# Transformer block: windowed attention, gated convolution and product-key experts

A Trainium2 kernel in Tile, and a series of changes to it. Each change is traced through the code, then its result is given.

The kernel walks four groups of two 128-token blocks: TensorE projects weight chunks against transposed inputs, each operand split into a high and a low F32R part, and with ScalarE and VectorE it does rotary attention over the current and previous block, a gated convolution and the first layer norm. For every block VectorE then picks the top 16 product keys per head, in the generator `chosen` that `project` advances one or two steps at a time. For the five blocks of `DENSE`, `gates_of_all` turns the picks into one-hot tiles in the `hot` slots, multiplies them into dense gates and stores these to `gd`. The second phase runs all experts densely over those blocks, while the three blocks of `ROWS` gather expert rows by indirect DMA on the GpSimd queue. Pool slots and the dependencies that the framework tracks order every writer and reader.

## The inputs

The reference program's inputs, by name, type and shape:

~~~text
x: float32 [1, 1024, 1024]
positions: int32 [1, 1024]
w_in: float32 [1, 1024, 2304]
b_in: float32 [1, 2304]
attn_sinks: float32 [1, 8]
conv_w: float32 [1, 3, 512]
w_out: float32 [1, 1024, 1024]
b_out: float32 [1, 1024]
ln1_g: float32 [1, 1024]
ln1_b: float32 [1, 1024]
w_pq: float32 [1, 1024, 2048]
sub_keys1: float32 [1, 128, 128]
sub_keys2: float32 [1, 128, 128]
u_experts: float32 [1, 16384, 1024]
v_experts: float32 [1, 16384, 1024]
ln2_g: float32 [1, 1024]
ln2_b: float32 [1, 1024]
~~~

## The kernel

This version passes the check below.

~~~python
import math
from contextlib import ExitStack
import numpy as np
import concourse.bacc as bacc
import concourse.bass as bass
import concourse.tile as tile
from concourse import mybir
from concourse.bass_utils import run_bass_kernel_spmd
from concourse.masks import make_identity
from concourse._compat import with_exitstack
F32 = mybir.dt.float32
F32R = mybir.dt.float32r
F16 = mybir.dt.float16
BF16 = mybir.dt.bfloat16
I32 = mybir.dt.int32
U32 = mybir.dt.uint32
AF = mybir.ActivationFunctionType
ALU = mybir.AluOpType
AX = mybir.AxisListType
PS = bass.MemoryType.PSUM
DR = bass.MemoryType.DRAM
P = 128
T = 1024
D = 1024
NJ = D // P
NB = T // P
HD = 64
NQH = 8
NH = 8
TOPK = 16
ROT = 16
ALPHA = 2.0 ** 0.25
EPS = 1e-5
NEG = -1.0e30
LOW = -3.0e38
MAGIC = 12582912.0
INV_FREQ = [float(np.float32(500000.0 ** (-i / ROT))) for i in range(0, ROT, 2)]
GROUPS = [[0, 1], [2, 3], [4, 5], [6, 7]]
DENSE = [0, 1, 2, 3, 4]
ROWS = [5, 6, 7]
D0 = DENSE[0]
ND = len(DENSE)
TD = ND * P
HALVES = [256, TD - 256] if TD > 512 else [TD]
NMAX = max(len(g) for g in GROUPS) * P
NC = 128
QUAD = 4
TG = 32
OT = 8
HB = 64
GSCALE = 2.0 ** 15
NGATHER = 4
TK = 6
ORDER = (0, 1)
AHEAD = 8
NW = 5
WIDTH = [TOPK // (a + 1) for a in range(TOPK)]
START = [sum(WIDTH[:a]) for a in range(TOPK)]
NCAND = sum(WIDTH)
def _pieces(value, bits, count):
    out = []
    for i in range(count - 1):
        m, e = math.frexp(value)
        p = math.ldexp(math.floor(m * 2 ** bits), e - bits)
        out.append(p)
        value -= p
    out.append(float(np.float32(value)))
    return out
@with_exitstack
def block_kernel(ctx: ExitStack, tc: tile.TileContext, d, out):
    nc = tc.nc
    act = nc.scalar.activation
    V = nc.vector
    G = nc.gpsimd
    const = ctx.enter_context(tc.tile_pool(name="const", bufs=1))
    dram = ctx.enter_context(tc.tile_pool(name="dram", bufs=1, space=DR))
    keep = ctx.enter_context(tc.tile_pool(name="keep", bufs=1))
    h1d = dram.tile([NB, P, D], F32, name="h1d")
    hTd = dram.tile([2, P, NJ, TD], F32, name="hTd")
    gd = dram.tile([TD // TG, P, NC, TG], F32, name="gd")
    ident = const.tile([P, P], F32, name="ident")
    make_identity(nc, ident)
    idx, gw, e12 = {}, {}, {}
    def layer_norm(o, src, par, small, sums=None):
        s = small.tile([P, 8], F32, name="lnst", bufs=2)
        junk = small.tile([P, D], F16, name="junk")
        if sums is None:
            act(junk, src, AF.Copy, accum_out=s[:, 0:1])
        else:
            V.tensor_reduce(s[:, 0:1], sums, axis=AX.X, op=ALU.add)
        V.tensor_scalar(s[:, 1:2], s[:, 0:1], -1.0 / D, None, op0=ALU.mult)
        act(junk, src, AF.Square, bias=s[:, 1:2], accum_out=s[:, 2:3])
        V.tensor_scalar(s[:, 3:4], s[:, 2:3], 1.0 / D, EPS, op0=ALU.mult, op1=ALU.add)
        act(s[:, 4:5], s[:, 3:4], AF.Sqrt)
        V.reciprocal(s[:, 5:6], s[:, 4:5])
        V.tensor_tensor(s[:, 6:7], s[:, 5:6], s[:, 5:6], op=ALU.mult)
        V.tensor_tensor(s[:, 6:7], s[:, 6:7], s[:, 3:4], op=ALU.mult)
        V.tensor_scalar(s[:, 6:7], s[:, 6:7], -0.5, 1.5, op0=ALU.mult, op1=ALU.add)
        V.tensor_tensor(s[:, 5:6], s[:, 5:6], s[:, 6:7], op=ALU.mult)
        V.scalar_tensor_tensor(o, src, s[:, 1:2], par[0], op0=ALU.add, op1=ALU.mult)
        V.scalar_tensor_tensor(o, o, s[:, 5:6], par[1], op0=ALU.mult, op1=ALU.add)
    def split(dh, dl, src, eng=nc.vector):
        act(dh, src, AF.Copy)
        eng.tensor_tensor(dl, src, dh.bitcast(F32), op=ALU.subtract)
    ln2d = d["lnp"].rearrange("(o a) e -> o a e", o=1)
    tk = ctx.enter_context(tc.tile_pool(name="tk", bufs=1))
    with ExitStack() as s1:
        p1 = s1.enter_context(tc.tile_pool(name="p1", bufs=1))
        gb = s1.enter_context(tc.tile_pool(name="gb", bufs=1))
        p2 = s1.enter_context(tc.tile_pool(name="p2", bufs=1))
        pk = s1.enter_context(tc.tile_pool(name="pk", bufs=2, space=PS))
        pm = s1.enter_context(tc.tile_pool(name="pm", bufs=2, space=PS))
        pt = s1.enter_context(tc.tile_pool(name="pt", bufs=2, space=PS))
        bias = p1.tile([P, 26], F32, name="bias")
        nc.sync.dma_start(bias, d["bias"])
        def topk16(vals, inds, src, scr, n):
            V.max(vals[:, 0:8], src)
            V.max_index(inds[:, 0:8], vals[:, 0:8], src)
            V.match_replace(scr[:, :n], vals[:, 0:8], src, LOW)
            V.max(vals[:, 8:16], scr[:, :n])
            V.max_index(inds[:, 8:16], vals[:, 8:16], scr[:, :n])
        def tree(m, o):
            V.tensor_tensor(m[:, :, 0:8], m[:, :, 0:8], m[:, :, 8:16], op=ALU.add)
            V.tensor_tensor(m[:, :, 0:4], m[:, :, 0:4], m[:, :, 4:8], op=ALU.add)
            V.tensor_tensor(m[:, :, 0:2], m[:, :, 0:2], m[:, :, 2:4], op=ALU.add)
            V.tensor_tensor(o, m[:, :, 0], m[:, :, 1], op=ALU.add)
        def gates_of_all(tb, e1, e2, g):
            f3 = gb.tile([P, 3, P], F32, name="f3")
            ei = gb.tile([P, P], I32, name="ei")
            V.tensor_copy(f3[:, 0], e1.rearrange("p h k -> p (h k)"))
            V.tensor_copy(ei, e2.rearrange("p h k -> p (h k)"))
            V.tensor_scalar(ei, ei, 7, None, op0=ALU.bitwise_and)
            V.tensor_copy(f3[:, 2], ei)
            V.tensor_tensor(f3[:, 1], e2.rearrange("p h k -> p (h k)"), f3[:, 2], op=ALU.subtract)
            tp = pk.tile([P, 4, P], F32, name="pk")
            for i in range(3):
                nc.tensor.transpose(tp[:, i], f3[:, i], ident)
            nc.tensor.transpose(tp[:, 3], g.rearrange("p h k -> p (h k)"), ident)
            iT = gb.tile([P, 5, P], F16, name="iT", bufs=2)
            act(iT[:, 0:3], tp[:, 0:3], AF.Copy)
            act(iT[:, 3], tp[:, 3], AF.Copy, scale=GSCALE)
            V.scalar_tensor_tensor(iT[:, 4], tp[:, 3], GSCALE, iT[:, 3], op0=ALU.mult, op1=ALU.subtract)
            def wide(o, i, n, step, t0):
                wshp = [P, n, HB // OT, OT]
                V.tensor_tensor(o.rearrange("p n (a t) -> p n a t", t=OT),
                                iT[:, i, t0:t0 + HB].rearrange("p (a t) -> p a t", t=OT)[:, None].to_broadcast(wshp),
                                keys[:, 0:n * step:step, None, :].to_broadcast(wshp), op=ALU.is_equal)
            shp = [P, P, OT]
            for t0 in range(0, P, TG):
                if t0 % HB == 0:
                    da = gb.tile([P, 16, HB], F16, name="da")
                    wide(da, 1, 16, 8, t0)
                    db = gb.tile([P, 3, 8, HB], F16, name="db")
                    wide(db[:, 0], 2, 8, 1, t0)
                    for i in (1, 2):
                        V.tensor_tensor(db[:, i], db[:, 0], iT[:, 2 + i, None, t0:t0 + HB].to_broadcast([P, 8, HB]),
                                        op=ALU.mult)
                st = [gb.tile([P, NC // 2, TG], F32, name="st", bufs=3) for _ in range(2)]
                for t1 in range(t0, t0 + TG, OT):
                    ts = slice(t1, t1 + OT)
                    td = slice(t1 % HB, t1 % HB + OT)
                    def mk(name):
                        return gb.tile(shp, F16, name=name, tag="hot", bufs=4)
                    o1, oh, ol = mk("o1"), mk("oh"), mk("ol")
                    V.tensor_tensor(o1, iT[:, 0, None, ts].to_broadcast(shp), keys, op=ALU.is_equal)
                    for o, i in ((oh, 1), (ol, 2)):
                        V.tensor_tensor(o.rearrange("p (a b) t -> p a b t", b=8),
                                        da[:, :, None, td].to_broadcast([P, 16, 8, OT]),
                                        db[:, i, None, :, td].to_broadcast([P, 16, 8, OT]), op=ALU.mult)
                    for t2 in range(0, OT, 4):
                        ps = pk.tile([P, 4, P], F32, name="pk")
                        for t in range(4):
                            nc.tensor.matmul(ps[:, t], oh[:, :, t2 + t], o1[:, :, t2 + t], start=True, stop=False)
                            nc.tensor.matmul(ps[:, t], ol[:, :, t2 + t], o1[:, :, t2 + t], start=False, stop=True)
                        tt = t1 - t0 + t2
                        for z in range(2):
                            act(st[z][:, :, tt:tt + 4].rearrange("p n t -> p t n"),
                                ps[:, :, z * 64:(z + 1) * 64], AF.Copy, scale=1.0 / GSCALE)
                    yield
                for z in range(2):
                    nc.sync.dma_start(gd[((tb - D0) * P + t0) // TG, :, z * 64:(z + 1) * 64], st[z])
        def product_keys(tb, v16, i16):
            cand = tk.tile([P, NH, NCAND], F32, name="cand")
            for a in range(8):
                w = WIDTH[a]
                V.tensor_tensor(cand[:, :, START[a]:START[a] + w], v16[:, 1, :, 0:w],
                                v16[:, 0, :, a:a + 1].to_broadcast([P, NH, w]), op=ALU.add)
            V.tensor_tensor(cand[:, :, START[8]:], v16[:, 0, :, 8:16],
                            v16[:, 1, :, 0:1].to_broadcast([P, NH, 8]), op=ALU.add)
            sc = tk.tile([P, NH, TOPK], F32, name="sc")
            pi = tk.tile([P, NH, TOPK], U32, name="pi")
            scr = tk.tile([P, P], F32, name="scr2", bufs=2)
            for h in range(NH):
                topk16(sc[:, h], pi[:, h], cand[:, h], scr, NCAND)
                if h % 2:
                    yield
            g = (keep if tb in ROWS else tk).tile([P, NH, TOPK], F32, name=f"g{tb}" if tb in ROWS else "g")
            V.tensor_tensor(g, sc, sc[:, :, 0:1].to_broadcast([P, NH, TOPK]), op=ALU.subtract)
            act(g, g, AF.Exp)
            gs = tk.tile([P, NH], F32, name="gs")
            V.tensor_reduce(gs, g, axis=AX.X, op=ALU.add)
            V.reciprocal(gs, gs)
            V.tensor_tensor(g, g, gs[:, :, None].to_broadcast([P, NH, TOPK]), op=ALU.mult)
            pf = tk.tile([P, NH, TOPK], F16, name="pf")
            V.tensor_copy(pf, pi)
            fi = tk.tile([P, 2, NH, TOPK], F16, name="fi")
            V.tensor_copy(fi, i16)
            df = tk.tile([P, 2, NH, TOPK], F16, name="df")
            V.tensor_copy(df[:, :, :, 0:1], fi[:, :, :, 0:1])
            V.tensor_tensor(df[:, :, :, 1:], fi[:, :, :, 1:], fi[:, :, :, :-1], op=ALU.subtract)
            e1 = tk.tile([P, NH, TOPK], F16, name="e1")
            e2 = tk.tile([P, NH, TOPK], F16, name="e2")
            HH = NH // 2
            for q in range(2):
                hs = slice(q * HH, (q + 1) * HH)
                shp = [P, HH, TOPK, TOPK]
                def mk(name):
                    return tk.tile(shp, F16, name=name, tag="dec", bufs=4)
                x1, x2 = mk("x1"), mk("x2")
                act(x1, df[:, 0, hs, :, None].to_broadcast(shp), AF.Copy)
                act(x2, df[:, 1, hs, :, None].to_broadcast(shp), AF.Copy)
                ge = mk("ge")
                V.tensor_tensor(ge, pf[:, hs, None, :].to_broadcast(shp), thr[:, None].to_broadcast(shp), op=ALU.is_ge)
                V.tensor_tensor(x1, x1, ge, op=ALU.mult)
                tree(x1, e1[:, hs])
                yield
                V.tensor_tensor(ge, ge, dst[:, None].to_broadcast(shp), op=ALU.mult)
                b = tk.tile([P, HH, TOPK], F16, name="b")
                tree(ge, b)
                V.tensor_tensor(b, pf[:, hs], b, op=ALU.subtract)
                yield
                g2 = mk("g2")
                V.tensor_tensor(g2, b[:, :, None, :].to_broadcast(shp), rnk[:, None].to_broadcast(shp), op=ALU.is_ge)
                V.tensor_tensor(x2, x2, g2, op=ALU.mult)
                tree(x2, e2[:, hs])
                yield
            e12[tb] = (e1, e2)
            gw[tb] = g
            if tb in ROWS:
                ef = tk.tile([P, NH, TOPK], F32, name="ef")
                V.scalar_tensor_tensor(ef, e1, 128.0, e2, op0=ALU.mult, op1=ALU.add)
                ix = keep.tile([P, NH * TOPK], I32, name=f"ix{tb}")
                V.tensor_copy(ix, ef.rearrange("p h k -> p (h k)"))
                idx[tb] = ix
            else:
                yield from gates_of_all(tb, e1, e2, g)
        NM = NMAX
        kT = p1.tile([P, 2, P + NM], F32, name="kT")
        utail = p1.tile([P, 4, 2], F32, name="utail")
        V.memset(utail, 0.0)
        vprev = None
        best = {}
        side = iter(())
        loads = []
        def weights(c):
            raw = p2.tile([P, NJ, P], F32, name="raw", tag="raw", bufs=4)
            loads.append(nc.sync.dma_start(raw, d["wall"][c]))
            wh = p2.tile([P, NJ, P], F32R, name="wh", bufs=2)
            wl = p2.tile([P, NJ, P], F32R, name="wl", bufs=2)
            split(wh, wl, raw, G)
            return wh, wl
        def project(c, mov, n, w=None):
            wh, wl = w or weights(c)
            ps = pm.tile([P, 512], F32, name="mm")
            mh, ml = mov
            for j in range(NJ):
                for i, (w, m) in enumerate(((wh, mh), (wh, ml), (wl, mh))):
                    nc.tensor.matmul(ps[:, :n], w[:, j], m[:, j, :n], start=(j == 0 and i == 0),
                                     stop=(j == NJ - 1 and i == 2))
            next(side, None)
            if c % 3:
                next(side, None)
            return ps
        def spans(gi):
            blocks = GROUPS[gi]
            return blocks, len(blocks), len(blocks) * P, blocks[0] * P
        def rows_in(gi):
            blocks, nb, n, t0 = spans(gi)
            first = weights(0)
            xh = p2.tile([P, NJ, NM], F32R, name="xh", tag="T", bufs=4)
            xl = p2.tile([P, NJ, NM], F32R, name="xl", tag="T", bufs=4)
            for j in range(0, NJ, 2):
                raw = p2.tile([P, 2, NM], F32, name="rawx", tag="raw", bufs=4)
                nc.sync.dma_start(raw[:, :, :n], d["xT"][:, j:j + 2, t0:t0 + n])
                split(xh[:, j:j + 2, :n], xl[:, j:j + 2, :n], raw[:, :, :n])
            qkv = p1.tile([P, nb, 768], F32, name="qkv", tag="qkv")
            for c in range(6):
                ps = project(c, (xh, xl), n, None if c else first)
                cT = p2.tile([P, NM], F32, name="cT", bufs=2)
                act(cT[:, :n], ps[:, :n], AF.Identity, bias=bias[:, c:c + 1])
                tp = pt.tile([P, 4, P], F32, name="tp")
                for b in range(nb):
                    nc.tensor.transpose(tp[:, b], cT[:, b * P:(b + 1) * P], ident)
                act(qkv[:, :, c * P:(c + 1) * P], tp[:, :nb], AF.Copy)
            return xh, xl, qkv
        def scores(gi, b, qkv):
            tb = GROUPS[gi][b]
            if b == 0 and gi:
                last = P * len(GROUPS[gi - 1])
                V.tensor_copy(kT[:, :, 0:P], kT[:, :, last:last + P])
            qk = qkv[:, b, 0:640].rearrange("p (h e) -> p h e", e=HD)
            ra = p1.tile([P, 10, ROT], F32, name="ra", bufs=2)
            rb = p1.tile([P, 10, ROT], F32, name="rb", bufs=2)
            V.tensor_tensor(ra, qk[:, :, 0:ROT], cs[:, tb:tb + 1].to_broadcast([P, 10, ROT]), op=ALU.mult)
            V.tensor_tensor(rb, qk[:, :, 0:ROT], sn[:, tb:tb + 1].to_broadcast([P, 10, ROT]), op=ALU.mult)
            V.tensor_tensor(qk[:, :, 0:8], ra[:, :, 0:8], rb[:, :, 8:16], op=ALU.subtract)
            V.tensor_tensor(qk[:, :, 8:16], ra[:, :, 8:16], rb[:, :, 0:8], op=ALU.add)
            kd = p1.tile([P, 2, 2, HD], F32, name="kd", bufs=2)
            V.tensor_copy(kd, qk[:, 8:10, None].to_broadcast([P, 2, 2, HD]))
            vn = p1.tile([P, P], F32, name="vn", bufs=3)
            V.tensor_copy(vn, qkv[:, b, 640:768])
            tp = pt.tile([P, 4, P], F32, name="tp")
            for c in range(4):
                nc.tensor.transpose(tp[:, c], qkv[:, b, c * P:(c + 1) * P], ident)
            qT = p1.tile([P, 4, P], F32, name="qT")
            act(qT, tp, AF.Copy, scale=HD ** -0.5)
            tp = pt.tile([P, 4, P], F32, name="tp")
            for c in range(2):
                nc.tensor.transpose(tp[:, c], kd[:, c].rearrange("p a e -> p (a e)"), ident)
            act(kT[:, :, (b + 1) * P:(b + 2) * P], tp[:, 0:2], AF.Copy)
            first = tb == 0
            k0 = P if first else 0
            nk = 2 * P - k0
            nm = p1.tile([P, NQH], F32, name="nm", bufs=2)
            den = p1.tile([P, NQH], F32, name="den", bufs=2)
            S = []
            for hp in range(2):
                s = p1.tile([P, 4, nk], F32, name="S", tag="t4k", bufs=TK)
                sp = [pm.tile([P, 2, 256], F32, name=f"sp{z}", tag="sp", bufs=2) for z in range(2)]
                for z in range(2):
                    nc.tensor.matmul(sp[z][:, :, :nk], identb, maskb[:, None, k0:].to_broadcast([P, 2, nk]),
                                     start=True, stop=False)
                for hh in range(2):
                    pr = 2 * hp + hh
                    for z in range(2):
                        zs = slice(z * HD, (z + 1) * HD)
                        nc.tensor.matmul(sp[z][:, hh, :nk], qT[zs, pr], kT[zs, pr // 2, b * P + k0:(b + 2) * P],
                                         start=False, stop=(hh == 1))
                h0 = 4 * hp
                for z in range(2):
                    V.tensor_reduce(nm[:, h0 + z:h0 + 4:2], sp[z][:, :, :nk], axis=AX.X, op=ALU.max, negate=True)
                V.tensor_tensor(nm[:, h0:h0 + 4], nm[:, h0:h0 + 4], nsinks[:, h0:h0 + 4], op=ALU.min)
                for z in range(2):
                    for hh in range(2):
                        h4 = 2 * hh + z
                        act(s[:, h4], sp[z][:, hh, :nk], AF.Exp, bias=nm[:, h0 + h4:h0 + h4 + 1],
                            accum_out=den[:, h0 + h4:h0 + h4 + 1])
                S.append(s)
            se = p1.tile([P, NQH], F32, name="se", bufs=2)
            V.tensor_tensor(se, sinks, nm, op=ALU.add)
            act(se, se, AF.Exp)
            V.tensor_tensor(den, den, se, op=ALU.add)
            V.reciprocal(den, den)
            return S, den, vn, k0, nk
        def values(b, y, S, den, vn, k0, nk):
            nonlocal vprev
            yh, yl = y
            po = pm.tile([P, NQH, HD], F32, name="po", tag="sp", bufs=2)
            for hp in range(2):
                pT = p1.tile([P, 4, nk], F32, name="pT", tag="t4k", bufs=TK)
                for hh in range(2):
                    tp = pt.tile([P, 2, nk], F32, name="tp")
                    for z in range(2):
                        for kk in range(0, nk, P):
                            nc.tensor.transpose(tp[:, z, kk:kk + P], S[hp][:, 2 * hh + z, kk:kk + P], ident)
                    act(pT[:, 2 * hh:2 * hh + 2], tp, AF.Copy)
                for h4 in range(4):
                    h = 4 * hp + h4
                    vs = slice((h // 4) * HD, (h // 4 + 1) * HD)
                    for kk in range(0, nk, P):
                        vt = vn if kk == nk - P else vprev
                        nc.tensor.matmul(po[:, h], pT[:, h4, kk:kk + P], vt[:, vs],
                                         start=(kk == 0), stop=(kk == nk - P))
            vprev = vn
            ya = p1.tile([P, NQH, HD], F32, name="ya")
            V.tensor_tensor(ya, po, den[:, :, None].to_broadcast([P, NQH, HD]), op=ALU.mult)
            tp = pt.tile([P, 4, P], F32, name="tp")
            for c in range(4):
                nc.tensor.transpose(tp[:, c], ya[:, 2 * c:2 * c + 2].rearrange("p a e -> p (a e)"), ident)
            split(yh[:, 0:4, b * P:(b + 1) * P], yl[:, 0:4, b * P:(b + 1) * P], tp)
        def conv(gi, c, x, y):
            blocks, nb, n, t0 = spans(gi)
            xh, xl = x
            yh, yl = y
            pc = project(10 + c, (xh, xl), n)
            gc = p2.tile([P, NM], F32, name="cT", bufs=2)
            act(gc[:, :n], pc[:, :n], AF.Identity, bias=bias[:, 10 + c:11 + c])
            px = project(14 + c, (xh, xl), n)
            u = p1.tile([P, NM + 2], F32, name="u")
            V.tensor_copy(u[:, 0:2], utail[:, c])
            V.scalar_tensor_tensor(u[:, 2:n + 2], px[:, :n], bias[:, 14 + c:15 + c], gc[:, :n],
                                   op0=ALU.add, op1=ALU.mult)
            V.tensor_copy(utail[:, c], u[:, n:n + 2])
            cv = p1.tile([P, NM], F32, name="cv")
            act(cv[:, :n], u[:, 0:n], AF.Copy, scale=convw[:, c, 0:1])
            for t in (1, 2):
                V.scalar_tensor_tensor(cv[:, :n], u[:, t:t + n], convw[:, c, t:t + 1], cv[:, :n],
                                       op0=ALU.mult, op1=ALU.add)
            pg = project(6 + c, (xh, xl), n)
            V.scalar_tensor_tensor(cv[:, :n], pg[:, :n], bias[:, 6 + c:7 + c], cv[:, :n],
                                   op0=ALU.add, op1=ALU.mult)
            split(yh[:, 4 + c, :n], yl[:, 4 + c, :n], cv[:, :n])
        def mixed(gi, y):
            blocks, nb, n, t0 = spans(gi)
            yh, yl = y
            r = p1.tile([P, nb, D], F32, name="r", tag="r")
            rsum = p1.tile([P, nb, 8], F32, name="rsum", bufs=2)
            with tc.issue_after(loads[-1].ins):
                nc.sync.dma_start(r, d["x"][t0:t0 + n].rearrange("(b p) e -> p b e", p=P))
            for c in range(8):
                ps = project(18 + c, (yh, yl), n)
                mT = p2.tile([P, NM], F32, name="cT", bufs=2)
                act(mT[:, :n], ps[:, :n], AF.Identity, bias=bias[:, 18 + c:19 + c])
                tp = pt.tile([P, 4, P], F32, name="tp")
                for b in range(nb):
                    nc.tensor.transpose(tp[:, b], mT[:, b * P:(b + 1) * P], ident)
                for b in range(nb):
                    rc = r[:, b, c * P:(c + 1) * P]
                    V.scalar_tensor_tensor(rc, rc, ALPHA, tp[:, b], op0=ALU.mult, op1=ALU.add,
                                           accum_out=rsum[:, b, c:c + 1])
            return r, rsum
        def normed(gi, r, rsum):
            blocks, nb, n, t0 = spans(gi)
            hh_ = p2.tile([P, NJ, NM], F32R, name="hh", tag="T", bufs=4)
            hl_ = p2.tile([P, NJ, NM], F32R, name="hl", tag="T", bufs=4)
            for b, tb in enumerate(blocks):
                layer_norm(r[:, b], r[:, b], (ln1[:, 0], ln1[:, 1]), p1, rsum[:, b])
                nc.sync.dma_start(h1d[tb], r[:, b])
                for q in range(2):
                    tp = pt.tile([P, 4, P], F32, name="tp")
                    for j in range(4):
                        nc.tensor.transpose(tp[:, j], r[:, b, (4 * q + j) * P:(4 * q + j + 1) * P], ident)
                    split(hh_[:, 4 * q:4 * q + 4, b * P:(b + 1) * P], hl_[:, 4 * q:4 * q + 4, b * P:(b + 1) * P], tp)
            lo, hi = [f(t for t in blocks if t in DENSE) if any(t in DENSE for t in blocks) else None
                      for f in (min, max)]
            if lo is not None:
                dsl = slice((lo - D0) * P, (hi + 1 - D0) * P)
                ssl = slice((lo - blocks[0]) * P, (hi + 1 - blocks[0]) * P)
                nc.sync.dma_start(hTd[0, :, :, dsl], hh_[:, :, ssl].bitcast(F32))
                nc.sync.dma_start(hTd[1, :, :, dsl], hl_[:, :, ssl].bitcast(F32))
            return hh_, hl_
        def keys_of(gi, h):
            blocks, nb, n, t0 = spans(gi)
            hh_, hl_ = h
            v16 = [tk.tile([P, 2, NH, TOPK], F32, name="v16", bufs=4) for b in range(nb)]
            i16 = [tk.tile([P, 2, NH, TOPK], U32, name="i16", bufs=4) for b in range(nb)]
            for c in range(16):
                ps = project(26 + c, (hh_, hl_), n)
                qq = p2.tile([P, NM], F32, name="cT", bufs=2)
                act(qq[:, :n], ps[:, :n], AF.Copy)
                sp = pt.tile([P, 4, P], F32, name="tp")
                for b in range(nb):
                    nc.tensor.matmul(sp[:, b], qq[:, b * P:(b + 1) * P], skT[:, c % 2], start=True, stop=True)
                for b in range(nb):
                    scr = tk.tile([P, P], F32, name="scr", bufs=2)
                    topk16(v16[b][:, c % 2, c // 2], i16[b][:, c % 2, c // 2], sp[:, b], scr, P)
            for b, tb in enumerate(blocks):
                best[tb] = (v16[b], i16[b])
        def chosen(gi):
            for tb in sorted(GROUPS[gi], key=lambda t: t in ROWS):
                yield from product_keys(tb, *best[tb])
        xin = rows_in(0)
        skT = const.tile([P, 2, P], F32, name="skT")
        nc.sync.dma_start(skT, d["skT"].rearrange("s p n -> p s n"))
        mask = p1.tile([P, 2 * P], F32, name="mask")
        G.memset(mask, 0.0)
        G.affine_select(out=mask, in_=mask, pattern=[[1, 2 * P]], compare_op=ALU.is_gt, fill=NEG,
                        base=0, channel_multiplier=-1)
        G.affine_select(out=mask, in_=mask, pattern=[[-1, 2 * P]], compare_op=ALU.is_ge, fill=NEG,
                        base=P, channel_multiplier=1)
        maskb = p1.tile([P, 2 * P], BF16, name="maskb")
        G.tensor_copy(maskb, mask)
        identb = p1.tile([P, P], BF16, name="identb")
        G.tensor_copy(identb, ident)
        convw = p1.tile([P, 4, 3], F32, name="convw")
        nc.sync.dma_start(convw, d["convw"])
        sinks = p1.tile([P, NQH], F32, name="sinks")
        nc.sync.dma_start(sinks, d["sinks"].to_broadcast([P, NQH]))
        nsinks = p1.tile([P, NQH], F32, name="nsinks")
        V.tensor_scalar(nsinks, sinks, -1.0, None, op0=ALU.mult)
        ln1 = p1.tile([P, 2, D], F32, name="ln1")
        nc.gpsimd.dma_start(ln1, d["lnp"].rearrange("(o a) e -> o a e", o=1)[:, 0:2].to_broadcast([P, 2, D]))
        thr = tk.tile([P, TOPK, TOPK], F16, name="thr")
        dst = tk.tile([P, TOPK, TOPK], F16, name="dst")
        rnk = tk.tile([P, TOPK, TOPK], F16, name="rnk")
        for r in range(TOPK):
            G.memset(thr[:, r], float(START[r]) if r else -1.0)
            G.memset(dst[:, r], float(START[r] - START[r - 1]) if r else 0.0)
            G.memset(rnk[:, r], float(r) if r else -1.0)
        keys = gb.tile([P, P, OT], F16, name="keys")
        G.iota(keys, pattern=[[1, P], [0, OT]], base=0, channel_multiplier=0,
               allow_small_or_imprecise_dtypes=True)
        cs = p1.tile([P, NB, ROT], F32, name="cs")
        sn = p1.tile([P, NB, ROT], F32, name="sn")
        posi = p1.tile([P, NB], I32, name="posi")
        nc.sync.dma_start(posi, d["pos"])
        posf = p1.tile([P, NB], F32, name="posf")
        V.tensor_copy(posf, posi)
        ang = p1.tile([P, NB, 8], F32, name="ang")
        for i, f in enumerate(INV_FREQ):
            V.tensor_scalar(ang[:, :, i], posf, f, None, op0=ALU.mult)
        n = p1.tile([P, NB, 8], F32, name="n")
        for scale, bits, count in ((4096.0, 7, 4), (1.0, 11, 3)):
            full = 2.0 * math.pi * scale
            V.tensor_scalar(n, ang, float(np.float32(1.0 / full)), MAGIC, op0=ALU.mult, op1=ALU.add)
            V.tensor_scalar(n, n, MAGIC, None, op0=ALU.subtract)
            for c in _pieces(full, bits, count):
                V.scalar_tensor_tensor(ang, n, -c, ang, op0=ALU.mult, op1=ALU.add)
        lim = float(np.nextafter(np.float32(math.pi), np.float32(0)))
        V.tensor_scalar(ang, ang, lim, -lim, op0=ALU.min, op1=ALU.max)
        act(sn[:, :, 0:8], ang, AF.Sin)
        V.tensor_scalar(n, ang, float(np.float32(math.pi / 2)), float(np.float32(2 * math.pi)),
                        op0=ALU.is_gt, op1=ALU.mult)
        V.tensor_scalar(ang, ang, float(np.float32(math.pi / 2)), None, op0=ALU.add)
        V.tensor_tensor(ang, ang, n, op=ALU.subtract)
        V.tensor_scalar(ang, ang, lim, -lim, op0=ALU.min, op1=ALU.max)
        act(cs[:, :, 0:8], ang, AF.Sin)
        V.tensor_copy(sn[:, :, 8:16], sn[:, :, 0:8])
        V.tensor_copy(cs[:, :, 8:16], cs[:, :, 0:8])
        for gi, blocks in enumerate(GROUPS):
            xh, xl, qkv = xin
            y = [p2.tile([P, NJ, NM], F32R, name=f"y{z}", tag="T", bufs=4) for z in range(2)]
            a = scores(gi, 0, qkv)
            conv(gi, 0, (xh, xl), y)
            b = scores(gi, 1, qkv)
            conv(gi, 1, (xh, xl), y)
            values(0, y, *a)
            conv(gi, 2, (xh, xl), y)
            values(1, y, *b)
            conv(gi, 3, (xh, xl), y)
            r, rsum = mixed(gi, y)
            if gi + 1 < len(GROUPS):
                xin = rows_in(gi + 1)
            h = normed(gi, r, rsum)
            keys_of(gi, h)
            for _ in side:
                pass
            side = chosen(gi)
    with ExitStack() as s2:
        gp = s2.enter_context(tc.tile_pool(name="gp", bufs=1, reuse_waits="tile"))
        pd = s2.enter_context(tc.tile_pool(name="pd", bufs=6, space=PS, reuse_waits="tile"))
        pg = s2.enter_context(tc.tile_pool(name="pg", bufs=1, space=PS, reuse_waits="tile"))
        dh = s2.enter_context(tc.tile_pool(name="dh", bufs=1, reuse_waits="tile"))
        dn = s2.enter_context(tc.tile_pool(name="dn", bufs=1, reuse_waits="tile"))
        lens = HALVES
        offs = [sum(lens[:i]) for i in range(len(lens))]
        hT = [dh.tile([P, NJ, TD], F32R, name=f"hT{z}") for z in range(2)]
        for j in range(NJ):
            for z in range(2):
                with tc.issue_after(loads[j - NJ].ins), tc.high_priority():
                    nc.sync.dma_start(hT[z][:, j].bitcast(F32), hTd[z, :, j])
        accT = None
        def second_norm(tb, src):
            par = []
            for i in (2, 3):
                p = gp.tile([P, D], F32, name="ln2", tag="t4k", bufs=NGATHER)
                G.dma_start(p, ln2d[:, i:i + 1].to_broadcast([P, 1, D]).rearrange("p a e -> p (a e)"))
                par.append(p)
            o = gp.tile([P, D], F32, name="o", tag="t4k", bufs=NGATHER)
            layer_norm(o, src, par, gp)
            G.dma_start(out[tb * P:(tb + 1) * P], o)
        W = {}
        gq = {}
        def up(c):
            q = c // QUAD
            raw = dn.tile([P, NJ, P], F32, name="uraw", tag="raw", bufs=4)
            nc.sync.dma_start(raw, d["uT"][c])
            uh = dn.tile([P, NJ, P], F32R, name="uh", tag="uh", bufs=2)
            ul = dn.tile([P, NJ, P], F32R, name="ul", tag="ul", bufs=2)
            split(uh, ul, raw)
            ps = [pd.tile([P, 512], F32, name="pd") for _ in lens]
            for j in range(NJ):
                for k, (w, z) in enumerate(((uh, 0), (uh, 1), (ul, 0))):
                    for i, n in enumerate(lens):
                        nc.tensor.matmul(ps[i][:, :n], w[:, j], hT[z][:, j, offs[i]:offs[i] + n], start=(j == 0 and k == 0),
                                         stop=(j == NJ - 1 and k == 2))
            if q not in gq:
                gq[q] = dn.tile([P, TD // TG, QUAD, TG], F32, name="gq", bufs=2)
                nc.sync.dma_start(gq[q], gd[:, :, q * QUAD:(q + 1) * QUAD].rearrange("a p c t -> p a c t"))
            ge = dn.tile([P, TD], F32, name="ge", bufs=2)
            for i, n in enumerate(lens):
                act(ge[:, offs[i]:offs[i] + n], ps[i][:, :n], AF.Gelu)
            V.tensor_tensor(ge.rearrange("p (a t) -> p a t", t=TG), ge.rearrange("p (a t) -> p a t", t=TG),
                            gq[q][:, :, c % QUAD], op=ALU.mult)
            wh = dn.tile([P, TD], F32R, name="Wh", bufs=NW)
            wl = dn.tile([P, TD], F32R, name="Wl", bufs=NW)
            split(wh, wl, ge)
            W[c] = (wh, wl)
        def values_of(q, jj, tags=("vh", "vl")):
            raw = dn.tile([P, 2, QUAD, P], F32, name="vraw", tag="raw", bufs=4)
            nc.sync.dma_start(raw, d["vL"][q, jj])
            vh = dn.tile([P, 2, QUAD, P], F32R, name="vh", tag=tags[0], bufs=2)
            vl = dn.tile([P, 2, QUAD, P], F32R, name="vl", tag=tags[1], bufs=2)
            split(vh, vl, raw, G)
            return vh, vl
        def add(q, j, v, halves):
            nonlocal accT
            if accT is None:
                accT = dn.tile([P, NJ, TD], F32, name="accT")
            vh, vl = v
            ps = {i: pd.tile([P, 512], F32, name="pd") for i in halves}
            for k in range(QUAD):
                wh, wl = W[q * QUAD + k]
                for p, (vv, w) in enumerate(((vh, wh), (vh, wl), (vl, wh))):
                    for i in halves:
                        n = lens[i]
                        nc.tensor.matmul(ps[i][:, :n], vv[:, j % 2, k], w[:, offs[i]:offs[i] + n],
                                         start=(k == 0 and p == 0), stop=(k == QUAD - 1 and p == 2))
            for i in halves:
                n = lens[i]
                o = accT[:, j, offs[i]:offs[i] + n]
                if q == 0:
                    act(o, ps[i][:, :n], AF.Copy)
                else:
                    V.tensor_tensor(o, o, ps[i][:, :n], op=ALU.add)
        def down(q, jj):
            v = values_of(q, jj)
            for j in (2 * jj, 2 * jj + 1):
                add(q, j, v, range(len(lens)))
        def finish(b):
            h1 = dn.tile([P, D], F32, name="h1f", tag="raw", bufs=4)
            nc.sync.dma_start(h1, h1d[DENSE[b]])
            sums = gp.tile([P, 2], F32, name="sums", bufs=2)
            for z in range(2):
                tp = pd.tile([P, 4, P], F32, name="pd")
                for j in range(4):
                    nc.tensor.transpose(tp[:, j], accT[:, 4 * z + j, b * P:(b + 1) * P], ident)
                hz = h1[:, z * 512:(z + 1) * 512]
                V.scalar_tensor_tensor(hz, hz, ALPHA, tp.rearrange("p a e -> p (a e)"), op0=ALU.mult, op1=ALU.add,
                                       accum_out=sums[:, z:z + 1])
            layer_norm(h1, h1, par, gp, sums)
            nc.sync.dma_start(out[DENSE[b] * P:(DENSE[b] + 1) * P], h1)
        def gathered(tb):
            g = gw[tb].rearrange("p h k -> p (h k)")
            h1 = gp.tile([P, D], F32, name="h1", tag="t4k", bufs=NGATHER)
            G.dma_start(h1, h1d[tb])
            h1p = pg.tile([P, D], F32, name="pg")
            act(h1p, h1, AF.Copy)
            a = gp.tile([P, P], F32, name="a", bufs=2)
            for k in range(P):
                row = gp.tile([P, D], F32, name="row", tag="t4k", bufs=NGATHER)
                G.indirect_dma_start(out=row, out_offset=None, in_=d["u"],
                                     in_offset=bass.IndirectOffsetOnAxis(ap=idx[tb][:, k:k + 1], axis=0))
                V.scalar_tensor_tensor(row, row, 1.0, h1p, op0=ALU.mult, op1=ALU.mult, accum_out=a[:, k:k + 1])
                yield
            act(a, a, AF.Gelu)
            V.tensor_tensor(a, a, g, op=ALU.mult)
            acc = pg.tile([P, D], F32, name="pg")
            h1 = gp.tile([P, D], F32, name="h1", tag="t4k", bufs=NGATHER)
            G.dma_start(h1, h1d[tb])
            act(acc, h1, AF.Copy, scale=ALPHA)
            for k in range(P):
                row = gp.tile([P, D], F32, name="row", tag="t4k", bufs=NGATHER)
                G.indirect_dma_start(out=row, out_offset=None, in_=d["v"],
                                     in_offset=bass.IndirectOffsetOnAxis(ap=idx[tb][:, k:k + 1], axis=0))
                V.scalar_tensor_tensor(acc, row, a[:, k:k + 1], acc, op0=ALU.mult, op1=ALU.add)
                yield
            second_norm(tb, acc)
        def all_gathered():
            for tb in ROWS:
                yield from gathered(tb)
        steps = all_gathered()
        total = 2 * P * len(ROWS)
        units = NC + NC // QUAD * 4
        done = 0
        def advance(u):
            nonlocal done
            while done < min(total, AHEAD + (total - AHEAD) * u * 10 // (9 * units)):
                next(steps, None)
                done += 1
        unit = 0
        last = NC // QUAD - 1
        for q in range(last + 1):
            seq = [(up, q * QUAD)]
            if q:
                seq += [(down, q - 1, jj) for jj in range(4)]
            seq += [(up, q * QUAD + i) for i in range(1, QUAD)]
            for f, *args in seq:
                f(*args)
                next(side, None)
                unit += 1
                advance(unit)
        vs = [values_of(last, jj, ("vh", "vl") if jj < 2 else ("uh", "ul")) for jj in range(4)]
        for _ in steps:
            pass
        par = []
        for i in (2, 3):
            p = gp.tile([P, D], F32, name="ln2", tag="t4k", bufs=NGATHER)
            nc.sync.dma_start(p, ln2d[:, i:i + 1].to_broadcast([P, 1, D]).rearrange("p a e -> p (a e)"))
            par.append(p)
        for i in ORDER:
            for j in range(NJ):
                add(last, j, vs[j // 2], [i])
            for b in range(offs[i] // P, (offs[i] + lens[i]) // P):
                finish(b)
def lay_out(i):
    def m(name):
        return np.asarray(i[name])
    f = np.ascontiguousarray
    x = m("x")[0]
    w = np.concatenate([m("w_in")[0], m("w_out")[0], m("w_pq")[0]], axis=1)
    nch = w.shape[1] // P
    return {
        "x": f(x),
        "xT": f(x.T.reshape(NJ, P, T).transpose(1, 0, 2)),
        "pos": f(m("positions")[0].reshape(NB, P).T),
        "wall": f(w.reshape(NJ, P, nch, P).transpose(2, 1, 0, 3)),
        "bias": f(np.concatenate([m("b_in")[0], m("b_out")[0]]).reshape(26, P).T),
        "sinks": f(m("attn_sinks")),
        "convw": f(m("conv_w")[0].reshape(3, 4, P).transpose(2, 1, 0)),
        "lnp": f(np.stack([m("ln1_g")[0], m("ln1_b")[0], m("ln2_g")[0], m("ln2_b")[0]])),
        "skT": f(np.stack([m("sub_keys1")[0].T, m("sub_keys2")[0].T])),
        "u": f(m("u_experts")[0]),
        "v": f(m("v_experts")[0]),
        "uT": f(m("u_experts")[0].reshape(NC, P, NJ, P).transpose(0, 3, 2, 1)),
        "vL": f(m("v_experts")[0].reshape(NC // QUAD, QUAD, P, NJ // 2, 2, P).transpose(0, 3, 2, 4, 1, 5)),
    }
def kernel(**inputs):
    nc = bacc.Bacc("TRN2", target_bir_lowering=False, num_devices=1)
    arrays = {f"in_{k}": a for k, a in lay_out(inputs).items()}
    d = {k[3:]: nc.dram_tensor(k, a.shape, mybir.dt.from_np(a.dtype), kind="ExternalInput").ap()
         for k, a in arrays.items()}
    out = nc.dram_tensor("out_0_dram", (T, D), F32, kind="ExternalOutput").ap()
    with tile.TileContext(nc, schedule_with_timeline_sim=True) as tc:
        block_kernel(tc, d, out)
    r = run_bass_kernel_spmd(nc, [arrays], core_ids=[0])
    return r.results[0]["out_0_dram"].reshape(1, T, D)
~~~

## The check

Each version is built for the chip and then run in the instruction-level simulator with its race detector on. The run must end, and the outputs must be finite and agree with the reference within bounds. A version can fail by a data race (a PSUM bank conflict among them), a semaphore race, a deadlock, NaN or inf, wrong values, a read of memory that it has not written, or a refusal by the build. The simulator fills memory that was never written with NaN and refuses most reads of bytes that still belong to an earlier tile. Tile gives a tile its slot at its first write; tiles of one tag take their slots in the order in which the code first writes them, while other ready work may be reordered; a deadlock over slots is found when the kernel is built.

## Change 1, to the kernel above

~~~diff
--- before.py
+++ after.py
@@ -81,9 +81,9 @@
     ident = const.tile([P, P], F32, name="ident")
     make_identity(nc, ident)
     idx, gw, e12 = {}, {}, {}
-    def layer_norm(o, src, par, small, sums=None):
+    def layer_norm(o, src, par, small, sums=None, spare=None):
         s = small.tile([P, 8], F32, name="lnst", bufs=2)
-        junk = small.tile([P, D], F16, name="junk")
+        junk = spare() if spare else small.tile([P, D], F16, name="junk")
         if sums is None:
             act(junk, src, AF.Copy, accum_out=s[:, 0:1])
         else:
@@ -140,12 +140,15 @@
             act(iT[:, 0:3], tp[:, 0:3], AF.Copy)
             act(iT[:, 3], tp[:, 3], AF.Copy, scale=GSCALE)
             V.scalar_tensor_tensor(iT[:, 4], tp[:, 3], GSCALE, iT[:, 3], op0=ALU.mult, op1=ALU.subtract)
+            i1w = gb.tile([P, P, OT], F16, name="i1w")
+            act(i1w, tp[:, 0, :, None].to_broadcast([P, P, OT]), AF.Copy)
             def wide(o, i, n, step, t0):
                 wshp = [P, n, HB // OT, OT]
                 V.tensor_tensor(o.rearrange("p n (a t) -> p n a t", t=OT),
                                 iT[:, i, t0:t0 + HB].rearrange("p (a t) -> p a t", t=OT)[:, None].to_broadcast(wshp),
                                 keys[:, 0:n * step:step, None, :].to_broadcast(wshp), op=ALU.is_equal)
             shp = [P, P, OT]
+            shr = [P, OT, P // OT, OT]
             for t0 in range(0, P, TG):
                 if t0 % HB == 0:
                     da = gb.tile([P, 16, HB], F16, name="da")
@@ -161,8 +164,12 @@
                     td = slice(t1 % HB, t1 % HB + OT)
                     def mk(name):
                         return gb.tile(shp, F16, name=name, tag="hot", bufs=4)
-                    o1, oh, ol = mk("o1"), mk("oh"), mk("ol")
-                    V.tensor_tensor(o1, iT[:, 0, None, ts].to_broadcast(shp), keys, op=ALU.is_equal)
+                    o1 = gb.tile([P, OT, P], F16, name="o1", tag="hot", bufs=4)
+                    oh, ol = mk("oh"), mk("ol")
+                    V.tensor_tensor(o1.rearrange("p t (a b) -> p t a b", b=OT),
+                                    i1w[:, ts, None, :].to_broadcast(shr),
+                                    row.rearrange("p (a b) -> p a b", b=OT)[:, None].to_broadcast(shr),
+                                    op=ALU.is_equal)
                     for o, i in ((oh, 1), (ol, 2)):
                         V.tensor_tensor(o.rearrange("p (a b) t -> p a b t", b=8),
                                         da[:, :, None, td].to_broadcast([P, 16, 8, OT]),
@@ -170,8 +177,8 @@
                     for t2 in range(0, OT, 4):
                         ps = pk.tile([P, 4, P], F32, name="pk")
                         for t in range(4):
-                            nc.tensor.matmul(ps[:, t], oh[:, :, t2 + t], o1[:, :, t2 + t], start=True, stop=False)
-                            nc.tensor.matmul(ps[:, t], ol[:, :, t2 + t], o1[:, :, t2 + t], start=False, stop=True)
+                            nc.tensor.matmul(ps[:, t], oh[:, :, t2 + t], o1[:, t2 + t], start=True, stop=False)
+                            nc.tensor.matmul(ps[:, t], ol[:, :, t2 + t], o1[:, t2 + t], start=False, stop=True)
                         tt = t1 - t0 + t2
                         for z in range(2):
                             act(st[z][:, :, tt:tt + 4].rearrange("p n t -> p t n"),
@@ -424,7 +431,8 @@
             hh_ = p2.tile([P, NJ, NM], F32R, name="hh", tag="T", bufs=4)
             hl_ = p2.tile([P, NJ, NM], F32R, name="hl", tag="T", bufs=4)
             for b, tb in enumerate(blocks):
-                layer_norm(r[:, b], r[:, b], (ln1[:, 0], ln1[:, 1]), p1, rsum[:, b])
+                layer_norm(r[:, b], r[:, b], (ln1[:, 0], ln1[:, 1]), p1, rsum[:, b],
+                           lambda: gb.tile([P, D], F16, name="junk", tag="hot", bufs=4))
                 nc.sync.dma_start(h1d[tb], r[:, b])
                 for q in range(2):
                     tp = pt.tile([P, 4, P], F32, name="tp")
@@ -490,6 +498,8 @@
         keys = gb.tile([P, P, OT], F16, name="keys")
         G.iota(keys, pattern=[[1, P], [0, OT]], base=0, channel_multiplier=0,
                allow_small_or_imprecise_dtypes=True)
+        row = gb.tile([P, P], F16, name="keyrow")
+        G.iota(row, pattern=[[1, P]], base=0, channel_multiplier=0, allow_small_or_imprecise_dtypes=True)
         cs = p1.tile([P, NB, ROT], F32, name="cs")
         sn = p1.tile([P, NB, ROT], F32, name="sn")
         posi = p1.tile([P, NB], I32, name="posi")
~~~

The change builds `o1` token-major from a widened index tile `i1w` and a key row `row`, reads it as `o1[:, t2 + t]`, and lets `normed` take `junk` from the `hot` tag. Two things are to be checked: whether the write and the matmul reads of `o1` address the same token's 128 keys, and whether `junk` can rotate through the four `hot` slots without a circular wait.

`o1` is `[P, OT, P]`, and its write views the last axis as 16 by 8 keys. `i1w[:, ts, None, :]` gives element (t, a, b) the first key of token `t1 + t`, because `i1w` repeats each column of `tp[:, 0]` `OT` = 8 times; `row` gives 8a + b. The matmuls read `o1[:, t2 + t]`, 128 columns for the 128 of `ps[:, t]`, beside `oh[:, :, t2 + t]`, built from `da` and `db` at `td`, whose first column there is the same token `t1`. Write and reads name the same token and keys.

`o1`, `oh`, `ol` and `junk` are 2,048 bytes per partition each, one `hot` slot. A `t1` pass emits the 16 matmuls that read its three tiles, and the copies that empty `ps`, before `yield`; in `normed` the `AF.Square` activation is the one access of `junk`. Each wait for one of the 4 slots therefore points back to earlier code, so no circle forms.

`i1w` adds to `gb` the 2,048 bytes that `p1` loses with `junk`. With `keyrow` the six SBUF pools need 206.2 KiB of the roughly 208 usable on the Trainium skill's SBUF page.

Verdict: it passes the check.

Result: the version passed the check.

## Change 2, to the kernel above

~~~diff
--- before.py
+++ after.py
@@ -170,8 +170,8 @@
                     for t2 in range(0, OT, 4):
                         ps = pk.tile([P, 4, P], F32, name="pk")
                         for t in range(4):
-                            nc.tensor.matmul(ps[:, t], oh[:, :, t2 + t], o1[:, :, t2 + t], start=True, stop=False)
-                            nc.tensor.matmul(ps[:, t], ol[:, :, t2 + t], o1[:, :, t2 + t], start=False, stop=True)
+                            nc.tensor.matmul(ps[:, t], oh[:, :, t2 + t], o1[:, t2 + t], start=True, stop=False)
+                            nc.tensor.matmul(ps[:, t], ol[:, :, t2 + t], o1[:, t2 + t], start=False, stop=True)
                         tt = t1 - t0 + t2
                         for z in range(2):
                             act(st[z][:, :, tt:tt + 4].rearrange("p n t -> p t n"),
~~~

The change indexes the moving operand of both matmuls in `gates_of_all` as `o1[:, t2 + t]` in place of `o1[:, :, t2 + t]`. Two things are to be checked: whether the free size of `o1[:, t2 + t]` equals the 128 columns of `ps[:, t]`, and whether that slice holds the first-key one-hot of the token that `oh[:, :, t2 + t]` selects.

`o1` comes from `mk("o1")` with `shp = [P, P, OT]`: 128 partitions, 128 keys, 8 tokens. The write keeps that order, since `keys` counts along the middle axis and `iT[:, 0, None, ts]` supplies 8 tokens along the last. The index `o1[:, t2 + t]` fixes the middle axis and leaves `OT` = 8 elements per partition. The output `ps[:, t]` is a slice of a `[P, 4, P]` tile and has 128 columns. The TensorE page of the Trainium skill gives a matmul as `lhsT.T @ rhs`, so the stationary `oh[:, :, t2 + t]` and this operand make a product of 128 by 8, which does not match a 128 by 128 output.

The slice also holds the wrong data: it tells, for all 8 tokens of the pass, whether the first key equals `t2 + t`, while `oh[:, :, t2 + t]` selects one token. That fault would show only in values. The sizes are met first, when the `start=True` matmul of the first `t1` pass is built, before any data exists, so the build refuses the kernel there.

Verdict: the build refuses it.

Result: the version was refused by the build.

~~~text
AssertionError: matmul output free dimension mismatch: expected 8 (rhs free dimension), but got 128
  line 270, in project: next(side, None)
  line 461, in chosen: yield from product_keys(tb, *best[tb])
  line 246, in product_keys: yield from gates_of_all(tb, e1, e2, g)
  line 173, in gates_of_all: nc.tensor.matmul(ps[:, t], oh[:, :, t2 + t], o1[:, t2 + t], start=True, stop=False)
~~~

## Change 3, on top of change 1

~~~diff
--- before.py
+++ after.py
@@ -164,12 +164,8 @@
                     td = slice(t1 % HB, t1 % HB + OT)
                     def mk(name):
                         return gb.tile(shp, F16, name=name, tag="hot", bufs=4)
-                    o1 = gb.tile([P, OT, P], F16, name="o1", tag="hot", bufs=4)
-                    oh, ol = mk("oh"), mk("ol")
-                    V.tensor_tensor(o1.rearrange("p t (a b) -> p t a b", b=OT),
-                                    i1w[:, ts, None, :].to_broadcast(shr),
-                                    row.rearrange("p (a b) -> p a b", b=OT)[:, None].to_broadcast(shr),
-                                    op=ALU.is_equal)
+                    o1, oh, ol = mk("o1"), mk("oh"), mk("ol")
+                    V.tensor_tensor(o1, iT[:, 0, None, ts].to_broadcast(shp), keys, op=ALU.is_equal)
                     for o, i in ((oh, 1), (ol, 2)):
                         V.tensor_tensor(o.rearrange("p (a b) t -> p a b t", b=8),
                                         da[:, :, None, td].to_broadcast([P, 16, 8, OT]),
@@ -177,8 +173,8 @@
                     for t2 in range(0, OT, 4):
                         ps = pk.tile([P, 4, P], F32, name="pk")
                         for t in range(4):
-                            nc.tensor.matmul(ps[:, t], oh[:, :, t2 + t], o1[:, t2 + t], start=True, stop=False)
-                            nc.tensor.matmul(ps[:, t], ol[:, :, t2 + t], o1[:, t2 + t], start=False, stop=True)
+                            nc.tensor.matmul(ps[:, t], oh[:, :, t2 + t], o1[:, :, t2 + t], start=True, stop=False)
+                            nc.tensor.matmul(ps[:, t], ol[:, :, t2 + t], o1[:, :, t2 + t], start=False, stop=True)
                         tt = t1 - t0 + t2
                         for z in range(2):
                             act(st[z][:, :, tt:tt + 4].rearrange("p n t -> p t n"),
~~~

The change builds `o1` again from `iT[:, 0]` and `keys` in shape `shp` and reads it as `o1[:, :, t2 + t]`, keeping `i1w`, `row` and the `hot`-tagged `junk`. Two things are to be checked: whether the axis order of `o1` agrees between its write and both matmuls, and whether `i1w`, written per block with one buffer, gets its slot back each time.

`mk("o1")` has shape `shp = [P, P, OT]`. `iT[:, 0, None, ts]` repeats 8 token columns along the key axis, and `keys`, filled by `pattern=[[1, P], [0, OT]]`, holds k at every (k, t). So `o1[:, k, t]` tells whether the first key of token `t1 + t` is k. Both matmuls read `o1[:, :, t2 + t]`: 128 keys, 8 elements apart, for the 128 columns of `ps[:, t]`, next to the same token of `oh` or `ol`. Axis order and size agree, and each `hot` tile stays 2,048 bytes per partition.

`i1w` has one buffer, and `gates_of_all` runs once for each of the 5 blocks of `DENSE`. With `o1` built from `iT` and `keys`, the activation that fills `i1w` is its one access, so for its slot the next block's write waits only for that earlier activation. The activation reads `tp`, which the four transposes before it fill. Of the 2 `pk` slots the first `ps` takes the other one, and the second `ps` waits for the readers of `tp`, all earlier in the code. Each wait points back, and the slot returns every time.

Verdict: it passes the check.

Result: the version passed the check.
